# A change to a kernel

A Trainium2 kernel in raw Bass. Each change is traced through the code before it is run; then its result is given, and at the end why.

## The inputs

From the reference program:

~~~python
D_MODEL = 1024
BATCH = 1
SEQ = 256
DEPTH = 1
HG_HEADS = 4
HG_DK = 128
HG_DV = 128
HG_KEY_WIDTH = HG_HEADS * HG_DK
HG_WIDTH = HG_HEADS * HG_DV
HG_CHUNK = 64
MB_HEADS = 8
MB_DH = 64
MB_WIDTH = MB_HEADS * MB_DH
MB_BLOCK = 256
MB_TOPK = 3
MB_QCHUNK = 16
REL_BUCKETS = 32
REL_MAX_DIST = 128
N_GROUPS = 4
EXPERTS_PER_GROUP = 8
N_EXPERTS = N_GROUPS * EXPERTS_PER_GROUP
TOP_K = 2
EXPERT_HIDDEN = 512
MOE_BLOCK = 128
DN_ALPHA = (2.0 * DEPTH) ** 0.25
DN_BETA = (8.0 * DEPTH) ** -0.25
NORM_EPS = 1e-5
IN_SIZES = (HG_KEY_WIDTH, HG_KEY_WIDTH, HG_WIDTH, HG_WIDTH, MB_WIDTH, MB_WIDTH, MB_WIDTH, D_MODEL, D_MODEL)
IN_COLS = sum(IN_SIZES)
DEPTH_2 = 2
N_MIXERS = 4
N_META = 16
Q_BLOCK = 128
EPS = 1e-6
POOL_WINDOWS = (2, 4, 8, 16)
N_POOL_GROUPS = len(POOL_WINDOWS)
POOL_GROUP = D_MODEL // N_POOL_GROUPS
N_HEADS = 16
HEAD_DIM = D_MODEL // N_HEADS
MLA_HEADS = 16
MLA_Q_RANK = 384
MLA_KV_RANK = 256
MLA_NOPE = 64
MLA_ROPE = 32
MLA_V = 64
ROPE_THETA = 10000.0
def setup_inputs(seed=0):
    out = dict(first_inputs(seed))
    for name, value in second_inputs(seed + 1).items():
        if name != "x":
            out[name + "_2"] = value
    return out
def setup_inputs(seed=0):
    import zlib
    import numpy as np
    out = dict(_drawn_inputs(seed))
    spreads = {}
    factors = {'b_in': 3.787,
     'lb_logits': 5.752,
     'hg_norm_g': 3.24,
     'rel_bias': 3.893,
     'b_group': 4.096,
     'b_expert': 7.213,
     'ln2_b': 13.742,
     'norm_mix_2': 3.107,
     'norm_ffn_2': 3.443,
     'pool_scale_2': 3.699,
     'final_norm_2': 8.03}
    for name, (base, spread) in spreads.items():
        noise = np.random.default_rng([zlib.crc32(name.encode()), seed]).standard_normal(out[name].shape)
        drawn = base * np.exp(spread * noise) if base else spread * noise
        out[name] = __import__('jax').numpy.asarray(drawn.astype(out[name].dtype))
    for name, factor in factors.items():
        out[name] = (out[name] * factor).astype(out[name].dtype)
    return out
~~~

## The kernel

This version passes the check below. Parts that the changes do not touch are left out, as marked.

~~~python
import math
import numpy as np
import concourse.bass as bass
from concourse import mybir
F32 = mybir.dt.float32
F32R = mybir.dt.float32r
U32 = mybir.dt.uint32
I32 = mybir.dt.int32
ALU = mybir.AluOpType
ACT = mybir.ActivationFunctionType
AX = mybir.AxisListType.X
D = 1024
S = 256
NMETA = 16
L = S + NMETA
DFF = 2816
ALPHA = 2.0 ** 0.25
CAP = 64
NE = 32
OVR = S - CAP
NROWS = NE * CAP + NE * OVR
FAR = 1.0e6
CM = {}
_at = 0
for _n, _w in (("ident", 128), ("trineg", 128), ("negones", 128), ("ones", 128), ("ustrict", 128),
               ("masks", 8 * 128), ("iota", 256), ("inv", 16), ("iota4", 4), ("iota32", 32)):
    CM[_n] = (_at, _w)
    _at += _w
CMW = _at
PC = {}
_at = 0
for _n, _w in (("b_in", 44), ("lb", 8), ("hgn", 4), ("nm", 16), ("nf", 16), ("ps", 8), ("fn", 8)):
    PC[_n] = (_at, _w)
    _at += _w
PCW = _at
def shape_constants():
    p = np.arange(128)
    cm = np.zeros((128, CMW), np.float32)
    def put(name, a):
        o, w = CM[name]
        cm[:, o:o + w] = a
    put("ident", np.eye(128))
    put("trineg", -(p[:, None] >= p[None, :]).astype(np.float32))
    put("negones", -1.0)
# ... lines 45 to 47 left out
    for m in (64, 32, 16, 8, 4, 2, 1):
        same = (p[:, None] // (2 * m)) == (p[None, :] // (2 * m))
        masks.append(same & (p[:, None] % (2 * m) < m) & (p[None, :] % (2 * m) >= m))
    masks.append(np.eye(128, dtype=bool))
    put("masks", np.concatenate(masks, 1).astype(np.float32))
    put("iota", np.arange(256)[None, :])
    put("inv", 1.0 / (np.arange(16) + 1.0)[None, :])
    put("iota4", np.arange(4)[None, :])
# ... lines 56 to 64 left out
    return cm, hot, scan
class Queue:
    def __init__(self, eng, sem):
        self.eng, self.sem, self.n, self.seen = eng, sem, 0, {}
    def wait(self, *tokens):
        for t in tokens:
            if t is not None and self.seen.get(t[0].name, 0) < t[1]:
                self.seen[t[0].name] = t[1]
                self.eng.wait_ge(t[0], t[1])
    def go(self, f):
        self.n += 1
        f(self.eng).then_inc(self.sem, 1)
        return self.sem, self.n
    def quiet(self, f):
        f(self.eng)
def build(nc, t, out):
    sems = []
    def sem(name):
        s = nc.alloc_semaphore(name)
        sems.append(s)
        return s
    pe, act, dve, pool, sp = (Queue(q, sem(n)) for q, n in (
        (nc.tensor, "s_pe"), (nc.scalar, "s_act"), (nc.vector, "s_dve"), (nc.gpsimd, "s_pool"), (nc.sync, "s_sp")))
    dma_count = {}
    def dma(q, dst, src, s, **kw):
        dma_count[s.name] = dma_count.get(s.name, 0) + 16
        q.quiet(lambda e: e.dma_start(dst, src, **kw).then_inc(s, 16))
        return s, dma_count[s.name]
    base = (nc.sbuf_base + 63) // 64 * 64
    KB = 1024
    def sb(name, cols, at, dt=F32, rows=128):
        return nc.alloc_sbuf_tensor_at(name, [rows, cols], dt, offset=base + at)
    def view(x, off, dims, p0=0, rows=128):
        a = x[:, :]
        w = a.ap[0][0]
        return bass.AP(tensor=a.tensor, offset=p0 * w + off, ap=[[w, rows]] + [list(v) for v in dims])
    PS = nc.alloc_psum_tensor("PS", [128, 4096], F32)
    def bank(b, off, *dims, p0=0, rows=128):
        return view(PS, 512 * b + off, dims, p0, rows)
    free = [None] * 8
    def mm(o, a, b, start, stop, last=False, **kw):
        f = lambda e: e.matmul(o, a, b, start=start, stop=stop, **kw)
        return pe.go(f) if last else pe.quiet(f)
    RN, HN = 6, 3
    raw = [sb(f"raw{i}", 2048, 8 * KB * i) for i in range(RN)]
    hi = [sb(f"hi{i}", 2048, 48 * KB + 8 * KB * i, F32R) for i in range(HN)]
    lo = [sb(f"lo{i}", 2048, 72 * KB + 8 * KB * i, F32R) for i in range(HN)]
    cm = sb("cm", CMW, 96 * KB)
    pc = sb("pc", PCW, 96 * KB + 7936)
    small = sb("small", 128, 96 * KB + 7936 + 512)
    A0 = 105 * KB
    def con(name, off=0, w=None, p0=0, rows=128):
        o, cw = CM[name]
        return view(cm, o + off, [[1, w or cw]], p0, rows)
    def par(name, i=0, w=1):
        return view(pc, PC[name][0] + i, [[1, w]])
    units = []
    def tcols(w, rows, c0, n):
        return w[rows[0]:rows[1], c0:c0 + n].rearrange("(c p) n -> p c n", p=128)
    win = t["w_in"]
    for nm in ("f", "q", "i", "mq", "mk", "mv", "g"):
        c0 = {"q": 0, "f": 512, "i": 1024, "g": 1536, "mq": 2048, "mk": 2560, "mv": 3072}[nm]
        for j in range(2):
            units.append((nm, j, tcols(win, (0, D), c0 + 256 * j, 256), 256, 8))
    for nm, c0 in (("ga", 3584), ("gb", 4608)):
        for j in range(4):
            units.append((nm, j, tcols(win, (0, D), c0 + 256 * j, 256), 256, 8))
    for nm in ("w_proj_a", "w_proj_b"):
        for j in range(2):
            units.append((nm, j, tcols(t[nm], (0, 512), 512 * j, 512), 512, 4))
    for j in range(4):
        units.append(("w_out", j, tcols(t["w_out"], (0, D), 256 * j, 256), 256, 8))
    def gu(e):
        for j in range(4):
            units.append(("gu", (e, j), tcols(t["w_gate_up"][e], (256 * j, 256 * j + 256), 0, 1024), 1024, 2))
    def dn(e):
        for j in range(2):
            units.append(("dn", (e, j), tcols(t["w_down"][e], (256 * j, 256 * j + 256), 0, 1024), 1024, 2))
    for e in range(NE):
        gu(e)
        if e:
            dn(e - 1)
    dn(NE - 1)
    def ffn_units(i):
        for f in range(11):
            units.append(("fg", (i, f), tcols(t["ffn_w_gate"][i], (0, D), 256 * f, 256), 256, 8))
            units.append(("fu", (i, f), tcols(t["ffn_w_up"][i], (0, D), 256 * f, 256), 256, 8))
        for c in range(4):
            for k in range(3):
                n = 8 if k < 2 else 6
                units.append(("fd", (i, c, k), tcols(t["ffn_w_down"][i], (1024 * k, 1024 * k + 128 * n), 256 * c, 256), 256, n))
    for g in range(4):
        units.append(("pw", g, tcols(t["pool_w"][g], (0, 256), 0, 256), 256, 2))
    ffn_units(0)
    for j in range(12):
        units.append(("qkv", j, tcols(t["sb_w_qkv"], (0, D), 256 * j, 256), 256, 8))
    for j in range(4):
        units.append(("wo", j, tcols(t["sb_w_o"], (0, D), 256 * j, 256), 256, 8))
    ffn_units(1)
    NU = len(units)
    s_raw = [sem(f"s_raw{i}") for i in range(RN)]
    loaded, hi_tok, lo_tok, used = {}, {}, {}, {}
    def load(i):
        if i >= NU:
            return
        _, _, src, n, c = units[i]
        if i >= RN:
            sp.wait(hi_tok[i - RN], lo_tok[i - RN])
        loaded[i] = dma(sp, view(raw[i % RN], 0, [[n, c], [1, n]]), src, s_raw[i % RN])
    state = {"prepped": 0, "next": 0}
    def prep():
# ... lines 176 to 181 left out
        hf = view(hi[i % HN], 0, [[1, n * c]]).bitcast(F32)
        act.wait(loaded[i], used.get(i - HN))
        hi_tok[i] = act.go(lambda e: e.copy(h, r))
        q = pool if kind == "dn" and units[i][1][1] == 0 else dve
        q.wait(loaded[i], hi_tok[i], used.get(i - HN))
        lo_tok[i] = q.go(lambda e: e.tensor_tensor(l, r, hf, ALU.subtract))
        load(i + RN)
    class Unit:
        pass
    def take(kind, tag):
        i = state["next"]
        state["next"] += 1
        assert units[i][0] == kind and units[i][1] == tag, (units[i][:2], kind, tag)
        while state["prepped"] <= min(i + 2, NU - 1):
            prep()
        pe.wait(hi_tok[i], lo_tok[i])
        u = Unit()
        n = units[i][3]
        u.i = i
        u.h = lambda k, c0, w: view(hi[i % HN], n * k + c0, [[1, w]])
        u.l = lambda k, c0, w: view(lo[i % HN], n * k + c0, [[1, w]])
        return u
    def release(u, tok):
        used[u.i] = tok
    def stationary_w(u, o, m, ks, xh, xl, start=True, stop=True):
        for n, k in enumerate(ks):
            a, b = start and n == 0, stop and n == len(ks) - 1
            mm(o, u.h(n, 128 * m, 128), xh(k), a, False)
            mm(o, u.h(n, 128 * m, 128), xl(k), False, False)
            tok = mm(o, u.l(n, 128 * m, 128), xh(k), False, b, last=(n == len(ks) - 1))
        return tok
    def moving_w(u, o, c0, w, ks, xh, xl, start=True, stop=True):
        for n, k in enumerate(ks):
            a, b = start and n == 0, stop and n == len(ks) - 1
            mm(o, xh(k), u.h(n, c0, w), a, False)
            mm(o, xl(k), u.h(n, c0, w), False, False)
            tok = mm(o, xh(k), u.l(n, c0, w), False, b, last=(n == len(ks) - 1))
        return tok
    at = A0
    def area(name, cols, dt=F32, rows=128):
        nonlocal at
        x = sb(name, cols, at, dt, rows)
        at += 4 * cols
        return x
    XH, XL = area("XH", 2048, F32R), area("XL", 2048, F32R)
    QT, BT, KT, VA, GT = (area(n, 1024) for n in ("QT", "BT", "KT", "VA", "GT"))
    MQ, MK, MV = (area(n, 1024) for n in ("MQ", "MK", "MV"))
    SGA, SGB = area("SGA", 2048), area("SGB", 2048)
    D0, D1 = area("D0", 1024), area("D1", 1024)
    at -= 4096
    SL = area("SL", 1024)
    QE, KE = area("QE", 1024), area("KE", 1024)
    AA0, AA1 = area("AA0", 1024), area("AA1", 512)
    TT = [area(f"TT{i}", 512) for i in range(2)]
    PT = area("PT", 768)
    rowp = area("rowp", 1060 , rows=1)
    assert at <= 207 * KB, at
    SCN = sb("SCN", 1024, A0 + 4 * (2048 * 2 + 1024 * 8 + 4096 + 1024))
    xraw = sb("xraw", 2048, A0 + 4 * (2048 * 2 + 1024 * 8))
    hot = sb("hot", 384, A0 + 4 * (2048 * 3 + 1024 * 8), rows=33)
    rbs = sb("rbs", 8, A0 + 4 * (2048 * 3 + 1024 * 8) + 1536, rows=33)
    wtab = sb("wtab", 384, A0 + 4 * (2048 * 3 + 1024 * 8) + 1600, rows=8)
    d_tab = nc.dram_tensor("d_tab", (8, 384), F32).ap()
    d_y = nc.dram_tensor("d_y", (NE * CAP, D), F32).ap()
    s_x, s_c, s_p, s_r, s_scn, s_hot, s_xt = (sem(n) for n in ("s_x", "s_c", "s_p", "s_r", "s_scn", "s_hot", "s_xt"))
    tx = dma(sp, xraw[:, :], t["xT"], s_x)
    load(0)
    tp = dma(act, pc[:, :], t["pc"], s_p)
    tr = dma(act, rowp[:, :], t["rows"], s_r)
    tcm = dma(act, cm[:, :], t["cm"], s_c)
    load(1)
    dma(act, rbs[:, :], t["rb"], s_hot)
    thot = dma(act, hot[:, :], t["hot"], s_hot)
    tscn = dma(act, SCN[:, :], t["scan"], s_scn)
    load(2)
    load(3)
    load(4)
    load(5)
    act.wait(tx)
    txh = act.go(lambda e: e.copy(XH[:, :], xraw[:, :]))
    dve.wait(tx, txh)
    txl = dve.go(lambda e: e.tensor_tensor(XL[:, :], xraw[:, :], XH[:, :].bitcast(F32), ALU.subtract))
    xh = lambda k: view(XH, 256 * k, [[1, 256]])
    xl = lambda k: view(XL, 256 * k, [[1, 256]])
    xht = lambda i: (lambda k: view(XH, 256 * k + 128 * i, [[1, 128]]))
    xlt = lambda i: (lambda k: view(XL, 256 * k + 128 * i, [[1, 128]]))
    sm = lambda o, w=1: view(small, o, [[1, w]])
    dve.wait(tp)
    a0 = dve.go(lambda e: e.tensor_tensor(sm(0, 4), par("lb", 0, 4), par("lb", 4, 4), ALU.max))
    dve.wait(a0)
    dve.go(lambda e: e.tensor_tensor(sm(4, 4), par("lb", 0, 4), sm(0, 4), ALU.subtract))
# ... lines 273 to 283 left out
    LB, OLB = 24, 28
    dve.go(lambda e: e.memset(QE[:, :], 0.0))
    tz = dve.go(lambda e: e.memset(KE[:, :], 0.0))
    s_tab = sem("s_tab")
    s_tt = [sem("s_tt0"), sem("s_tt1")]
    pe.wait(thot)
    tk = mm(bank(7, 0, [1, 384], rows=8), rbs[:, :], hot[:, :], True, True, last=True)
# ... lines 291 to 296 left out
    def toeplitz(pair, q):
        return dma(q, view(TT[pair % 2], 0, [[256, 2], [1, 256]]),
                   bass.AP(tensor=d_tab.tensor, offset=768 * pair, ap=[[1, 128], [384, 2], [1, 256]]), s_tt[pair % 2])
    tt_tok = {0: toeplitz(0, pool), 1: toeplitz(1, pool)}
    nproj = [0]
    def project_t(nm, j, evac):
        b = nproj[0] % 3
        nproj[0] += 1
        u = take(nm, j)
        pe.wait(free[b], txh, txl)
        for m in range(2):
            tok = stationary_w(u, bank(b, 256 * m, [1, 256]), m, range(8), xh, xl)
        release(u, tok)
        free[b] = evac(b, tok)
    def project_n(nm, j, row, evac):
        b = nproj[0] % 3
        nproj[0] += 1
        u = take(nm, j)
        pe.wait(free[b], txh, txl, tr, tcm)
        for i in range(2):
            o = bank(b, 256 * i, [1, 256])
            mm(o, con("ones", p0=0, rows=1), view(rowp, row + 256 * j, [[1, 256]], rows=1), True, False)
            tok = moving_w(u, o, 0, 256, range(8), xht(i), xlt(i), start=False)
        release(u, tok)
        free[b] = evac(b, tok)
    fk = {}
    def evac_f(j):
        def f(b, tok):
            act.wait(tok, tp, nb)
            for m in range(2):
                h = 2 * j + m
                act.go(lambda e: e.activation(view(BT, 256 * h, [[1, 256]]), bank(b, 256 * m, [1, 256]), ACT.Sigmoid, bias=par("b_in", 4 + h)))
                r = act.go(lambda e: e.activation(view(KT, 256 * h, [[1, 256]]), bank(b, 256 * m, [1, 256]), ACT.Sigmoid, bias=sm(32 + h), scale=-1.0))
                dve.wait(r, tlb)
                fk["k", h] = dve.go(lambda e: e.tensor_scalar(view(KT, 256 * h, [[1, 256]]), view(KT, 256 * h, [[1, 256]]), sm(OLB + h), None, ALU.mult))
                fk["f", h] = dve.go(lambda e: e.tensor_scalar(view(BT, 256 * h, [[1, 256]]), view(BT, 256 * h, [[1, 256]]), sm(OLB + h), sm(LB + h), ALU.mult, ALU.add))
            return r
        return f
    def evac_act(dst, bcol, func, key):
        def f(b, tok):
            act.wait(tok, tp)
            for m in range(2):
                r = act.go(lambda e, m=m: e.activation(dst(m), bank(b, 256 * m, [1, 256]), func, bias=par("b_in", bcol + m)))
            fk[key] = r
            return r
        return f
    def evac_tok(dst, key):
        def f(b, tok):
            dve.wait(tok)
            r = dve.go(lambda e: e.tensor_copy(dst, bank(b, 0, [256, 2], [1, 256])))
            fk[key] = r
            return r
        return f
# ... lines 350 to 357 left out
    DE = [D0, D1]
    LV = [128, 64, 32, 16, 8, 4, 2, 1, 0]
# ... lines 360 to 434 left out
    for nm, c0, dst in (("mq", 16, MQ), ("mk", 20, MK)):
# ... lines 436 to 452 left out
    for h in range(4):
        dve.wait(fk["g", h // 2])
        fk["gn"] = dve.go(lambda e, h=h: e.tensor_scalar(view(GT, 256 * h, [[1, 256]]), view(GT, 256 * h, [[1, 256]]), par("hgn", h), None, ALU.mult))
    def gate(nm, j, c0, dst):
        project_t(nm, j, evac_act(lambda m: view(dst, 256 * (2 * j + m), [[1, 256]]), c0 + 2 * j, ACT.Sigmoid, (nm, j)))
    OT = sb("OT", 1024, A0 + 4 * (2048 * 2 + 1024 * 8 + 4096))
    SQ = QE
    OAH = sb("OAH", 1024, A0 + 4 * (2048 * 2), F32R)
    OAL = sb("OAL", 1024, A0 + 4 * (2048 * 2 + 1024), F32R)
    OBH = sb("OBH", 1024, A0 + 4 * (2048 * 2 + 2048), F32R)
    OBL = sb("OBL", 1024, A0 + 4 * (2048 * 2 + 3072), F32R)
# ... lines 464 to 498 left out
    def moba_scores(g):
# ... lines 500 to 505 left out
        x = TT[g % 2]
        dve.wait(r, tt_tok[g], moba["sl"], moba["pt"][0], moba["pt"][1])
        r0 = dve.go(lambda e: e.scalar_tensor_tensor(view(SL, 0, [[384, 2], [1, 128]]), bank(3, 0, [512, 2], [1, 128]), 0.125,
                                                     view(x, 127, [[256, 2], [-1, 128]]), ALU.mult, ALU.add))
# ... lines 510 to 565 left out
    MXH = sb("MXH", 2048, A0, F32R)
    MXL = sb("MXL", 2048, A0 + 8192, F32R)
    xdone = used[state["next"] - 1]
    mix = {}
    for w, src, sg, need in (("w_proj_a", (OAH, OAL), SGA, (toh, tol)), ("w_proj_b", (OBH, OBL), SGB, moba["hl"])):
# ... lines 571 to 594 left out
    LG = sb("LG", 1024, A0 + 56 * KB)
    LBT = sb("LBT", 1024, A0 + 60 * KB)
    s_ln, s_ln2 = sem("s_ln"), sem("s_ln2")
    def bcast_row(q, dst, src, s_ln):
        return dma(q, dst[:, :], bass.AP(tensor=src.tensor, offset=src.offset, ap=[[0, 128], [1, 1024]]), s_ln)
    act_last_sg = mix["b", 1]
# ... lines 601 to 614 left out
    X1 = sb("X1", 2048, A0 + 16 * KB)
    X1H = sb("X1H", 2048, A0, F32R)
    X1L = sb("X1L", 2048, A0 + 8 * KB, F32R)
    RTR = sb("RTR", 1024, A0 + 24 * KB)
    ST = sb("ST", 64, A0 + 28 * KB)
# ... lines 620 to 640 left out
    for i in range(2):
        dve.wait(mix["o", i], txt)
        r = dve.go(lambda e, i=i: e.scalar_tensor_tensor(view(X1, 1024 * i, [[1, 1024]]), view(xtok, 1024 * i, [[1, 1024]]), ALPHA,
                                                         bank(4 + 2 * i, 0, [1, 1024]), ALU.mult, ALU.add))
        free[4 + 2 * i] = free[5 + 2 * i] = r
        x1_tok.append(layer_norm(i, X1, LG, LBT, r, tln))
    wout_done = used[state["next"] - 1]
    X1T = sb("X1T", 2048, A0 + 32 * KB)
    WR = sb("WR", 288, A0 + 40 * KB)
    s_wr = sem("s_wr")
    act.wait(*x1_tok)
    twr = dma(act, WR[:, :], t["wr"], s_wr)
    for i in range(2):
        pe.wait(x1_tok[i])
        pe.wait(free[2 * i], free[2 * i + 1])
        for k in range(8):
            r = pe.go(lambda e, i=i, k=k: e.transpose(bank(2 * i, 128 * k, [1, 128]), view(X1, 1024 * i + 128 * k, [[1, 128]]), con("ident"))) \
                if k == 7 else pe.quiet(lambda e, i=i, k=k: e.transpose(bank(2 * i, 128 * k, [1, 128]), view(X1, 1024 * i + 128 * k, [[1, 128]]), con("ident")))
        act.wait(r)
        free[2 * i] = free[2 * i + 1] = act.go(lambda e, i=i: e.copy(view(X1T, 128 * i, [[256, 8], [1, 128]]), bank(2 * i, 0, [128, 8], [1, 128])))
    pe.wait(twr, free[0], free[2], free[4], tr)
    for i in range(2):
        o = bank(4, 64 * i, [1, 36])
        mm(o, con("ones", rows=1), view(rowp, 1024, [[1, 36]], rows=1), True, False)
        for k in range(8):
            r = mm(o, view(X1T, 256 * k + 128 * i, [[1, 128]]), view(WR, 36 * k, [[1, 36]]), False, k == 7, last=(k == 7))
    act.wait(wout_done, *x1_tok)
    tx1h = act.go(lambda e: e.copy(X1H[:, :], X1[:, :]))
    rt = lambda o, *d: view(RTR, o, list(d))
    LGT, GP, GM, GI, EXP, OH, EM, ES, V8, I8, EF, O0, O1, OS, RK, RKM, CNT, RA, DST, ROW, TMP = \
        0, 72, 88, 104, 120, 128, 136, 200, 216, 232, 250, 256, 320, 384, 448, 512, 576, 640, 648, 656, 664
    UI = sb("UI", 64, A0 + 28 * KB + 256, U32)
    dve.wait(r)
    r0 = dve.go(lambda e: e.tensor_copy(rt(LGT, [36, 2], [1, 36]), bank(4, 0, [64, 2], [1, 36])))
    free[4] = r0
    r = dve.go(lambda e: e.memset(rt(GP, [1, 16]), -3.0e38))
    dve.wait(r, r0)
    r = dve.go(lambda e: e.tensor_copy(rt(GP, [8, 2], [1, 4]), rt(LGT, [36, 2], [1, 4])))
    dve.wait(r)
    for i in range(2):
        r = dve.go(lambda e, i=i: e.max(rt(GM + 8 * i, [1, 8]), rt(GP + 8 * i, [1, 8])))
    dve.wait(r)
    for i in range(2):
        r = dve.go(lambda e, i=i: e.max_index(view(UI, 8 * i, [[1, 8]]), rt(GM + 8 * i, [1, 8]), rt(GP + 8 * i, [1, 8])))
    r2 = dve.go(lambda e: e.tensor_tensor(rt(TMP, [4, 2], [1, 4]), rt(GP, [8, 2], [1, 4]), rt(GM, [8, 2], [0, 4]), ALU.subtract))
    act.wait(r2)
    re = act.go(lambda e: e.activation(rt(TMP, [1, 8]), rt(TMP, [1, 8]), ACT.Exp))
    dve.wait(r)
    r = dve.go(lambda e: e.tensor_copy(rt(GI, [1, 2]), view(UI, 0, [[8, 2]])))
    dve.wait(r)
    r = dve.go(lambda e: e.tensor_tensor(rt(OH, [4, 2], [1, 4]), view(cm, CM["iota4"][0], [[0, 2], [1, 4]]), rt(GI, [1, 2], [0, 4]), ALU.is_equal))
    dve.wait(r)
    r = dve.go(lambda e: e.tensor_tensor(rt(EM, [32, 2], [8, 4], [1, 8]), rt(LGT + 4, [36, 2], [8, 4], [1, 8]), rt(OH, [4, 2], [1, 4], [0, 8]), ALU.mult))
    dve.wait(r)
    r = dve.go(lambda e: e.tensor_reduce(rt(ES, [8, 2], [1, 8]), rt(EM, [32, 2], [1, 8], [8, 4]), AX, ALU.add))
    dve.wait(r)
    for i in range(2):
        r = dve.go(lambda e, i=i: e.max(rt(V8 + 8 * i, [1, 8]), rt(ES + 8 * i, [1, 8])))
    dve.wait(r)
    for i in range(2):
        r = dve.go(lambda e, i=i: e.max_index(view(UI, 16 + 8 * i, [[1, 8]]), rt(V8 + 8 * i, [1, 8]), rt(ES + 8 * i, [1, 8])))
    dve.wait(r)
    r = dve.go(lambda e: e.tensor_copy(rt(EF, [2, 2], [1, 2]), view(UI, 16, [[8, 2], [1, 2]])))
    dve.wait(r)
    r = dve.go(lambda e: e.scalar_tensor_tensor(rt(EF, [2, 2], [1, 2]), rt(GI, [1, 2], [0, 2]), 8.0, rt(EF, [2, 2], [1, 2]), ALU.mult, ALU.add))
    dve.wait(r)
    for a, o in ((0, O0), (1, O1)):
        r = dve.go(lambda e, a=a, o=o: e.tensor_tensor(rt(o, [32, 2], [1, 32]), view(cm, CM["iota32"][0], [[0, 2], [1, 32]]), rt(EF + a, [2, 2], [0, 32]), ALU.is_equal))
    dve.wait(r)
    ros = dve.go(lambda e: e.tensor_tensor(rt(OS, [1, 64]), rt(O0, [1, 64]), rt(O1, [1, 64]), ALU.add))
    pe.wait(ros, free[5])
    mm(bank(5, 0, [1, 32]), con("ustrict"), rt(OS, [1, 32]), True, True)
    mm(bank(5, 32, [1, 32]), con("ones"), rt(OS, [1, 32]), True, False)
    mm(bank(5, 32, [1, 32]), con("ustrict"), rt(OS + 32, [1, 32]), False, True)
    mm(bank(5, 64, [1, 32]), con("ones"), rt(OS, [1, 32]), True, False)
    r = mm(bank(5, 64, [1, 32]), con("ones"), rt(OS + 32, [1, 32]), False, True, last=True)
    GW = 700
    dve.wait(re)
    dve.go(lambda e: e.tensor_reduce(rt(GW, [1, 2]), rt(TMP, [4, 2], [1, 4]), AX, ALU.add))
    rd = dve.go(lambda e: e.tensor_tensor(rt(GW + 2, [1, 2]), rt(V8 + 1, [8, 2]), rt(V8, [8, 2]), ALU.subtract))
    act.wait(rd)
    rd = act.go(lambda e: e.activation(rt(GW + 2, [1, 2]), rt(GW + 2, [1, 2]), ACT.Exp))
    dve.wait(rd)
    rd = dve.go(lambda e: e.tensor_scalar(rt(GW + 4, [1, 2]), rt(GW + 2, [1, 2]), 1.0, None, ALU.add))
    dve.wait(rd)
    rd = dve.go(lambda e: e.tensor_tensor(rt(GW + 4, [1, 2]), rt(GW + 4, [1, 2]), rt(GW, [1, 2]), ALU.mult))
    dve.wait(rd)
    rd = dve.go(lambda e: e.reciprocal(rt(GW + 6, [1, 2]), rt(GW + 4, [1, 2])))
    dve.wait(rd)
    tw = dve.go(lambda e: e.tensor_tensor(rt(GW + 8, [1, 2]), rt(GW + 6, [1, 2]), rt(GW + 2, [1, 2]), ALU.mult))
    W0, W1 = GW + 6, GW + 8
    dve.wait(r)
    rr = dve.go(lambda e: e.tensor_copy(rt(RK, [1, 64]), bank(5, 0, [1, 64])))
    rc = dve.go(lambda e: e.tensor_copy(rt(CNT, [1, 32]), bank(5, 64, [1, 32])))
    free[5] = rc
    dve.wait(rr)
    for a, o in ((0, O0), (1, O1)):
        r = dve.go(lambda e, o=o: e.tensor_tensor(rt(RKM, [1, 64]), rt(RK, [1, 64]), rt(o, [1, 64]), ALU.mult))
        dve.wait(r)
        r = dve.go(lambda e, a=a: e.tensor_reduce(rt(RA + a, [2, 2]), rt(RKM, [32, 2], [1, 32]), AX, ALU.add))
        dve.wait(r)
    OV, OD, OVM = 680, 684, 688
    r = dve.go(lambda e: e.tensor_scalar(rt(OV, [1, 4]), rt(RA, [1, 4]), float(CAP), None, ALU.is_ge))
    dve.go(lambda e: e.tensor_scalar(rt(OVM, [1, 4]), rt(RA, [1, 4]), float(CAP), None, ALU.is_lt))
    dve.go(lambda e: e.scalar_tensor_tensor(rt(DST, [1, 4]), rt(EF, [1, 4]), float(CAP), rt(RA, [1, 4]), ALU.mult, ALU.add))
    r = dve.go(lambda e: e.scalar_tensor_tensor(rt(OD, [1, 4]), rt(EF, [1, 4]), float(OVR), rt(RA, [1, 4]), ALU.mult, ALU.add))
    dve.wait(r)
    dve.go(lambda e: e.tensor_tensor(rt(ROW, [1, 4]), rt(DST, [1, 4]), rt(OVM, [1, 4]), ALU.mult))
    r = dve.go(lambda e: e.scalar_tensor_tensor(rt(OD, [1, 4]), rt(OD, [1, 4]), float(-CAP), rt(OV, [1, 4]), ALU.add, ALU.mult))
    dve.wait(r)
    dve.go(lambda e: e.tensor_copy(view(UI, 32, [[1, 4]]), rt(ROW, [1, 4])))
    trow = dve.go(lambda e: e.tensor_copy(view(UI, 36, [[1, 4]]), rt(OD, [1, 4])))
    tdst = dve.go(lambda e: e.scalar_tensor_tensor(rt(DST, [1, 4]), rt(OV, [1, 4]), FAR, rt(DST, [1, 4]), ALU.mult, ALU.add))
    dve.wait(tdst)
    dve.wait(tx1h)
    tx1l = dve.go(lambda e: e.tensor_tensor(X1L[:, :], X1[:, :], X1H[:, :].bitcast(F32), ALU.subtract))
    XS = [sb(f"XS{i}", 4096, A0 + 41 * KB + 16 * KB * i, F32R) for i in range(2)]
    SS = [sb(f"SS{i}", 512, A0 + 73 * KB + 2 * KB * i, F32R) for i in range(2)]
    SF = sb("SF", 512, A0 + 29 * KB)
    DG = sb("DG", 8, A0 + 31 * KB)
    T1 = sb("T1", 1024, A0 + 77 * KB, rows=64)
    G1 = sb("G1", 1024, A0 + 81 * KB, rows=64)
    HM = sb("HM", 512, A0 + 85 * KB, rows=64)
    T2 = sb("T2", 1024, A0 + 87 * KB, rows=64)
    YY = [sb(f"YY{i}", 1024, A0 + 91 * KB + 4 * KB * i, rows=64) for i in range(2)]
    HT = [sb(f"HT{i}", 512, A0 + 32 * KB + 2 * KB * i, F32R) for i in range(2)]
    GB, DB, TB, SB_ = 0, 2, 4, (5, 6)
    xs_tok, xs_free, ss_free = {}, [None, None], [None, None]
    ex = {}
    def select(g):
        x = SS[g % 2]
        pool.wait(tdst, tcm, ss_free[g % 2], ex.get("dg"))
        r = pool.go(lambda e: e.tensor_scalar(view(DG, 0, [[1, 4]]), rt(DST, [1, 4]), float(-256 * g), None, ALU.add))
        pool.wait(r, ex.get("sf"))
        for i in range(2):
            rs = pool.go(lambda e, i=i: e.tensor_scalar(view(SF, 256 * i, [[1, 256]]), con("iota"), view(DG, 2 * i, [[1, 1]]), None, ALU.is_equal))
            r2 = pool.go(lambda e, i=i: e.tensor_scalar(view(x, 256 * i, [[1, 256]]), con("iota"), view(DG, 2 * i + 1, [[1, 1]]), None, ALU.is_equal))
        pool.wait(r2)
        ex["dg"] = r2
        r = pool.go(lambda e: e.tensor_tensor(x[:, :], x[:, :].bitcast(F32), SF[:, :], ALU.add))
        ex["sf"] = r
        ex["sel", g] = r
    def gather(g, ks):
        for k in ks:
            b = SB_[k % 2]
            pe.wait(ex["sel", g], tx1h, tx1l, free[b])
            for half, x in ((0, X1H), (1, X1L)):
                for i in range(2):
                    r = mm(bank(b, 256 * half, [1, 256]), view(x, 1024 * i + 128 * k, [[1, 128]]), view(SS[g % 2], 256 * i, [[1, 256]]),
                           i == 0, i == 1, last=(half == 1 and i == 1))
            act.wait(r, xs_free[g % 2])
            free[b] = act.go(lambda e, b=b, k=k: e.copy(view(XS[g % 2], 512 * k, [[64, 2], [128, 4], [1, 64]]), bank(b, 0, [256, 2], [64, 4], [1, 64])))
            xs_tok[g, k] = free[b]
            if k == 7:
                ss_free[g % 2] = r
    def up(e):
        g = e // 4
        for j in range(4):
            u = take("gu", (e, j))
            if j == 0:
                pe.wait(free[GB], free[GB + 1])
            for kk in range(2):
                k = 2 * j + kk
                pe.wait(xs_tok[g, k])
                x = view(XS[g % 2], 512 * k + 128 * (e % 4), [[1, 128]])
                for c in range(2):
                    o = bank(GB + c, 0, [1, 512])
                    mm(o, x, u.h(kk, 512 * c, 512), k == 0, False)
                    tok = mm(o, x, u.l(kk, 512 * c, 512), False, k == 7, last=(kk == 1 and c == 1))
            release(u, tok)
        if e % 4 == 3:
            xs_free[g % 2] = tok
        act.wait(tok, ex.get("g1"))
        ra = act.go(lambda q: q.copy(T1[:, :], bank(GB, 0, [1, 1024], p0=64, rows=64)))
        dve.wait(ra, ex.get("hm"))
        r = dve.go(lambda q: q.tensor_tensor(G1[:, :], bank(GB, 0, [1, 1024], rows=64), T1[:, :], ALU.add))
        free[GB] = free[GB + 1] = ex["g1"] = r
        act.wait(r)
        r = act.go(lambda q: q.activation(view(T1, 0, [[1, 512]], rows=64), view(G1, 0, [[1, 512]], rows=64), ACT.Silu))
        dve.wait(r, ex.get("tr"))
        ex["hm"] = ex["g1"] = dve.go(lambda q: q.tensor_tensor(HM[:, :], view(T1, 0, [[1, 512]], rows=64), view(G1, 512, [[1, 512]], rows=64), ALU.mult))
    def turn(e):
        pe.wait(ex["hm"], free[TB])
        for k in range(4):
            f = lambda q, k=k: q.transpose(bank(TB, 64 * k, [1, 64]), view(HM, 128 * k, [[1, 128]], rows=64), con("ident", w=64, rows=64))
            r = pe.go(f) if k == 3 else pe.quiet(f)
        ex["tr"] = r
        x = HT[e % 2]
        act.wait(r, ex.get(("down", e - 2)))
        ra = act.go(lambda q: q.copy(view(x, 0, [[128, 4], [1, 64]]), bank(TB, 0, [64, 4], [1, 64])))
        dve.wait(ra, ex.get(("down", e - 2)))
        rb = dve.go(lambda q: q.tensor_tensor(view(x, 64, [[128, 4], [1, 64]]), bank(TB, 0, [64, 4], [1, 64]), view(x, 0, [[128, 4], [1, 64]]).bitcast(F32), ALU.subtract))
        free[TB] = rb
        ex["ht", e] = (ra, rb)
    s_y = [sem("s_y0"), sem("s_y1")]
    y_tok = {}
    def down(e):
        x = HT[e % 2]
        for j in range(2):
            u = take("dn", (e, j))
            if j == 0:
                pe.wait(free[DB], free[DB + 1], *ex["ht", e])
            for kk in range(2):
                k = 2 * j + kk
                for c in range(2):
                    o = bank(DB + c, 0, [1, 512])
                    s = view(x, 128 * k, [[1, 128]])
                    mm(o, s, u.h(kk, 512 * c, 512), k == 0, False)
                    tok = mm(o, s, u.l(kk, 512 * c, 512), False, k == 3, last=(kk == 1 and c == 1))
            release(u, tok)
        ex["down", e] = tok
        act.wait(tok, ex.get("t2"))
        ra = act.go(lambda q: q.copy(T2[:, :], bank(DB, 0, [1, 1024], p0=64, rows=64)))
        dve.wait(ra, y_tok.get(e - 2))
        y = YY[e % 2]
        r = dve.go(lambda q: q.tensor_tensor(y[:, :], bank(DB, 0, [1, 1024], rows=64), T2[:, :], ALU.add))
        free[DB] = free[DB + 1] = ex["t2"] = r
        pool.wait(r)
        y_tok[e] = dma(pool, d_y[CAP * e:CAP * (e + 1), :], y[:, :], s_y[e % 2])
    act.wait(*[free[4], rd])
    select(0)
    gather(0, range(8))
    for e in range(NE):
        g = e // 4
        if e % 4 == 0 and g + 1 < 8:
            select(g + 1)
        up(e)
        if e:
            down(e - 1)
        if g + 1 < 8:
            gather(g + 1, (2 * (e % 4), 2 * (e % 4) + 1))
        turn(e)
    down(NE - 1)
    RR = [sb(f"RR{i}", 1024, A0 + 41 * KB + 4 * KB * i) for i in range(4)]
    LG2 = sb("LG2", 1024, A0 + 57 * KB)
    LB2 = sb("LB2", 1024, A0 + 61 * KB)
    tln_q = sp
    ln2_wait = used[max(k for k in used if units[k][0] == "gu")]
    s_g = [sem(f"s_g{i}") for i in range(4)]
    pool.wait(trow, y_tok[NE - 2], y_tok[NE - 1], ln2_wait)
    bcast_row(pool, LG2, t["ln2_g"], s_ln2)
    tln2 = bcast_row(pool, LB2, t["ln2_b"], s_ln2)
    rr_tok = []
    for n in range(4):
        dma_count[s_g[n].name] = 16
        pool.quiet(lambda e, n=n: e.indirect_dma_start(RR[n][:, :], None, d_y, bass.IndirectOffsetOnAxis(ap=view(UI, 32 + n, [[1, 1]]), axis=0)).then_inc(s_g[n], 16))
        rr_tok.append((s_g[n], 16))
    X2 = X1
    x2_tok = []
    for i in range(2):
        o = view(X1, 1024 * i, [[1, 1024]])
        dve.wait(rr_tok[2 * i], tw)
        r = dve.go(lambda e, i=i: e.tensor_scalar(RR[2 * i][:, :], RR[2 * i][:, :], rt(W0 + i, [1, 1]), None, ALU.mult))
        dve.wait(r, rr_tok[2 * i + 1])
        r = dve.go(lambda e, i=i: e.scalar_tensor_tensor(RR[2 * i][:, :], RR[2 * i + 1][:, :], rt(W1 + i, [1, 1]), RR[2 * i][:, :], ALU.mult, ALU.add))
        dve.wait(r)
        r = dve.go(lambda e, i=i, o=o: e.scalar_tensor_tensor(o, o, ALPHA, RR[2 * i][:, :], ALU.mult, ALU.add))
        x2_tok.append(layer_norm(i, X1, LG2, LB2, r, tln2))
    HH = sb("HH", 8 * L, A0 + 34 * KB + 2048)
    HW = 8 * L * 4
    assert HW == 8704
    AH = sb("AH", 8 * L + 128, A0, F32R)
    AL = sb("AL", 8 * L + 128, A0 + HW + 512, F32R)
    o2 = A0 + 2 * (HW + 512)
    HH = sb("HH2", 8 * L, o2 + 6 * KB)
    assert o2 + 6 * KB >= A0 + 24 * KB
    o2 += 6 * KB + HW
    RS = sb("RS", L, o2)
    o2 += 4 * L
    AF = sb("AF", 8 * L, o2)
    o2 += HW
    FH = sb("FH", 22 * L, o2, F32R)
    FL = sb("FL", 22 * L, o2 + 88 * L, F32R)
    F2 = [sb(f"F2{i}", 2 * L, o2 + 2 * 88 * L + 8 * L * i) for i in range(2)]
    assert o2 + 2 * 88 * L + 16 * L <= 207 * KB, (o2 + 2 * 88 * L + 16 * L) / KB
    s_m = sem("s_m")
    pool.wait(*x2_tok)
    tmeta = dma(pool, view(HH, 0, [[L, 8], [1, NMETA]]), t["metaT"].rearrange("p (c n) -> p c n", c=8), s_m)
    hh_tok = [tmeta]
    for i in range(2):
        pe.wait(x2_tok[i])
        pe.wait(free[2 * i], free[2 * i + 1])
        for k in range(8):
            f = lambda e, i=i, k=k: e.transpose(bank(2 * i, 128 * k, [1, 128]), view(X1, 1024 * i + 128 * k, [[1, 128]]), con("ident"))
            r = pe.go(f) if k == 7 else pe.quiet(f)
        act.wait(r, x2_tok[1])
        free[2 * i] = free[2 * i + 1] = act.go(lambda e, i=i: e.copy(view(HH, NMETA + 128 * i, [[L, 8], [1, 128]]), bank(2 * i, 0, [128, 8], [1, 128])))
        hh_tok.append(free[2 * i])
    dve.wait(r)
    dve.go(lambda e: e.memset(view(AH, 8 * L, [[1, 128]]).bitcast(F32), 0.0))
# ... lines 931 to 933 left out
    def rms(gname, gi, ready, afree):
        act.wait(*ready)
        act.wait(*afree)
        for half in range(2):
            r = act.go(lambda e, half=half: e.activation(hc(AF, 4 * half, 4), hc(HH, 4 * half, 4), ACT.Square))
            pe.wait(r, free[7])
            for k in range(4 * half, 4 * half + 4):
                tk = mm(bank(7, 0, [1, L]), con("ones"), hc(AF, k), k == 0, k == 7, last=(k == 7))
        dve.wait(tk)
        r = dve.go(lambda e: e.tensor_scalar(RS[:, :], bank(7, 0, [1, L]), 1.0 / D, 1e-6, ALU.mult, ALU.add))
# ... lines 944 to 953 left out
    def halves(toks, wfree):
        out = []
        act.wait(*wfree)
        dve.wait(*wfree)
        for c in range(0, 8, 4):
            act.wait(toks[c + 3])
            rh = act.go(lambda e, c=c: e.copy(hc(AH, c, 4), hc(AF, c, 4)))
            dve.wait(rh)
            rl = dve.go(lambda e, c=c: e.tensor_tensor(hc(AL, c, 4), hc(AF, c, 4), hc(AH, c, 4).bitcast(F32), ALU.subtract))
            out += [(rh, rl)] * 4
        return out
    A1T = rms("nm", 0, hh_tok, ())
    PW = sb("PW", 8 * L, A0 + 2 * (HW + 512) + 6 * KB + 2 * HW + 4 * L)
    PB = sb("PB", 8 * L, A0 + 2 * (HW + 512) + 6 * KB + 3 * HW + 4 * L)
# ... lines 968 to 972 left out
        src, dst = AF, PW
# ... lines 974 to 1065 left out
    WA = 432
    BA, BE, BS = ([sb(f"{n}{i}", WA, o3 + 4 * WA * (3 * i + j)) for i in range(2)] for j, n in enumerate(("BA", "BE", "BS")))
# ... lines 1068 to 1100 left out
    TL = ((128, 0, 272, 0), (128, 128, 144, 272), (16, 256, 16, 416))
    att = {}
    o_tok = {}
    def att_scores(h):
# ... lines 1105 to 1112 left out
        A, E, P = BA[w], BE[w], BS[w]
# ... lines 1114 to 1130 left out
    def mask(x, tok):
        pool.wait(tok)
        for n, _, _, col in TL:
            a = view(x, col, [[1, n]], rows=n)
            r = pool.go(lambda e, a=a, n=n: e.affine_select(out=a, in_=a, compare_op=ALU.is_gt, fill=0.0, base=0, pattern=[[1, n]], channel_multiplier=-1))
        return r
    def att_decay(h):
        b, w = 2 * (h % 2), h % 2
        P = BS[w]
        pe.wait(att["sp", h])
        kw = dict(skip_group_check=True)
        x = lambda i, off, wd: view(P, TL[i][3] + off, [[1, wd]], rows=TL[i][0])
# ... lines 1143 to 1149 left out
        A = BA[w]
# ... lines 1151 to 1156 left out
    def att_out(h):
        w, c = h % 2, h // 2
        bo = 4 + c % 2
        A = BA[w]
# ... lines 1161 to 1197 left out
    OUTB = sb("OUTB", 2048, A0)
    s_o = [sem("s_o0"), sem("s_o1")]
    fin = []
    for i in range(2):
# ... lines 1202 to 1209 left out
        r = q.go(f)
        sp.wait(r)
        fin.append(dma(sp, out[0, 128 * i:128 * (i + 1), :], view(OUTB, 1024 * i, [[1, 1024]]), s_o[i]))
    sp.wait(*fin)
    sp.wait(ttab, y_tok[NE - 1], y_tok[NE - 2])
    assert state["next"] == NU
def layout(inputs):
# ... lines 1217 to 1237 left out
def kernel(**inputs):
    import concourse.bacc as _bacc
    from concourse.bass_utils import run_bass_kernel_spmd as _run
    nc = _bacc.Bacc("TRN2", target_bir_lowering=False, num_devices=1)
    arrays, args = {}, {}
    for name, a in layout(inputs).items():
        arrays[f"in_{name}_dram"] = a
        args[name] = nc.dram_tensor(f"in_{name}_dram", a.shape, mybir.dt.from_np(a.dtype), kind="ExternalInput").ap()
    out = nc.dram_tensor("out_0_dram", (1, S, D), F32, kind="ExternalOutput").ap()
    build(nc, args, out)
    r = _run(nc, [arrays], core_ids=[0])
    return r.results[0]["out_0_dram"]
~~~

## The check

Each version is built for the chip and then run in the instruction-level simulator with its race detector on. The run must end, and the outputs must be finite and agree with the reference within bounds. A version can fail by a data race, a semaphore race, a deadlock, NaN or inf, wrong values, a read of memory that it has not written, or a refusal by the build. The simulator fills memory that was never written with NaN and refuses most reads of bytes that still belong to an earlier tile.

## Change 1, to the kernel above

~~~diff
--- before.py
+++ after.py
@@ -18,7 +18,6 @@
 CAP = 64
 NE = 32
 OVR = S - CAP
-NROWS = NE * CAP + NE * OVR
 FAR = 1.0e6
 CM = {}
 _at = 0
@@ -242,6 +241,7 @@
     rbs = sb("rbs", 8, A0 + 4 * (2048 * 3 + 1024 * 8) + 1536, rows=33)
     wtab = sb("wtab", 384, A0 + 4 * (2048 * 3 + 1024 * 8) + 1600, rows=8)
     d_tab = nc.dram_tensor("d_tab", (8, 384), F32).ap()
+    d_o = nc.dram_tensor("d_o", (NE * OVR, D), F32).ap()
     d_y = nc.dram_tensor("d_y", (NE * CAP, D), F32).ap()
     s_x, s_c, s_p, s_r, s_scn, s_hot, s_xt = (sem(n) for n in ("s_x", "s_c", "s_p", "s_r", "s_scn", "s_hot", "s_xt"))
     tx = dma(sp, xraw[:, :], t["xT"], s_x)
@@ -670,6 +670,7 @@
     LGT, GP, GM, GI, EXP, OH, EM, ES, V8, I8, EF, O0, O1, OS, RK, RKM, CNT, RA, DST, ROW, TMP = \
         0, 72, 88, 104, 120, 128, 136, 200, 216, 232, 250, 256, 320, 384, 448, 512, 576, 640, 648, 656, 664
     UI = sb("UI", 64, A0 + 28 * KB + 256, U32)
+    FLAG, OV, OD, OVM, MAXC = 40, 680, 684, 688, 692
     dve.wait(r)
     r0 = dve.go(lambda e: e.tensor_copy(rt(LGT, [36, 2], [1, 36]), bank(4, 0, [64, 2], [1, 36])))
     free[4] = r0
@@ -739,7 +740,6 @@
         dve.wait(r)
         r = dve.go(lambda e, a=a: e.tensor_reduce(rt(RA + a, [2, 2]), rt(RKM, [32, 2], [1, 32]), AX, ALU.add))
         dve.wait(r)
-    OV, OD, OVM = 680, 684, 688
     r = dve.go(lambda e: e.tensor_scalar(rt(OV, [1, 4]), rt(RA, [1, 4]), float(CAP), None, ALU.is_ge))
     dve.go(lambda e: e.tensor_scalar(rt(OVM, [1, 4]), rt(RA, [1, 4]), float(CAP), None, ALU.is_lt))
     dve.go(lambda e: e.scalar_tensor_tensor(rt(DST, [1, 4]), rt(EF, [1, 4]), float(CAP), rt(RA, [1, 4]), ALU.mult, ALU.add))
@@ -749,7 +749,14 @@
     r = dve.go(lambda e: e.scalar_tensor_tensor(rt(OD, [1, 4]), rt(OD, [1, 4]), float(-CAP), rt(OV, [1, 4]), ALU.add, ALU.mult))
     dve.wait(r)
     dve.go(lambda e: e.tensor_copy(view(UI, 32, [[1, 4]]), rt(ROW, [1, 4])))
-    trow = dve.go(lambda e: e.tensor_copy(view(UI, 36, [[1, 4]]), rt(OD, [1, 4])))
+    r = dve.go(lambda e: e.tensor_copy(view(UI, 36, [[1, 4]]), rt(OD, [1, 4])))
+    dve.wait(r)
+    dve.go(lambda e: e.scalar_tensor_tensor(rt(OD, [1, 4]), rt(OVM, [1, 4]), -FAR, rt(OD, [1, 4]), ALU.mult, ALU.add))
+    r = dve.go(lambda e: e.tensor_reduce(rt(MAXC, [1, 1]), rt(CNT, [1, 32]), AX, ALU.max))
+    dve.wait(r)
+    r = dve.go(lambda e: e.tensor_scalar(rt(MAXC, [1, 1]), rt(MAXC, [1, 1]), float(CAP), None, ALU.is_gt))
+    dve.wait(r)
+    trow = dve.go(lambda e: e.tensor_copy(view(UI, FLAG, [[1, 1]]), rt(MAXC, [1, 1])))
     tdst = dve.go(lambda e: e.scalar_tensor_tensor(rt(DST, [1, 4]), rt(OV, [1, 4]), FAR, rt(DST, [1, 4]), ALU.mult, ALU.add))
     dve.wait(tdst)
     dve.wait(tx1h)
@@ -793,6 +800,7 @@
             xs_tok[g, k] = free[b]
             if k == 7:
                 ss_free[g % 2] = r
+                ex["last_gather"] = r
     def up(e):
         g = e // 4
         for j in range(4):
@@ -871,21 +879,101 @@
             gather(g + 1, (2 * (e % 4), 2 * (e % 4) + 1))
         turn(e)
     down(NE - 1)
-    RR = [sb(f"RR{i}", 1024, A0 + 41 * KB + 4 * KB * i) for i in range(4)]
-    LG2 = sb("LG2", 1024, A0 + 57 * KB)
-    LB2 = sb("LB2", 1024, A0 + 61 * KB)
-    tln_q = sp
-    ln2_wait = used[max(k for k in used if units[k][0] == "gu")]
+    RR = [sb(f"RR{i}", 1024, A0 + 4 * KB * i) for i in range(4)]
+    LG2 = sb("LG2", 1024, A0 + 77 * KB)
+    LB2 = sb("LB2", 1024, A0 + 81 * KB)
     s_g = [sem(f"s_g{i}") for i in range(4)]
-    pool.wait(trow, y_tok[NE - 2], y_tok[NE - 1], ln2_wait)
+    pool.wait(trow, y_tok[NE - 2], y_tok[NE - 1], ex["last_gather"], ex["t2"])
+    rr_tok = []
+    for n in range(4):
+        pool.quiet(lambda e: e.indirect_dma_start(RR[n][:, :], None, d_y, bass.IndirectOffsetOnAxis(ap=view(UI, 32 + n, [[1, 1]]), axis=0)).then_inc(s_g[n], 16))
+        rr_tok.append((s_g[n], 16))
     bcast_row(pool, LG2, t["ln2_g"], s_ln2)
     tln2 = bcast_row(pool, LB2, t["ln2_b"], s_ln2)
-    rr_tok = []
-    for n in range(4):
-        dma_count[s_g[n].name] = 16
-        pool.quiet(lambda e, n=n: e.indirect_dma_start(RR[n][:, :], None, d_y, bass.IndirectOffsetOnAxis(ap=view(UI, 32 + n, [[1, 1]]), axis=0)).then_inc(s_g[n], 16))
-        rr_tok.append((s_g[n], 16))
-    X2 = X1
+    s_ov = [sem(f"s_ov_{n}") for n in ("pe", "act", "dve", "pool", "sp")]
+    s_ow, s_oy, s_og = sem("s_ow"), sem("s_oy"), [sem(f"s_og{i}") for i in range(4)]
+    before = [(q.sem, q.n) for q in (pe, act, dve, pool)] + rr_tok + [tln2]
+    engines = (nc.tensor, nc.scalar, nc.vector, nc.gpsimd, nc.sync)
+    for q in (pe, act, dve, pool, sp):
+        q.wait(trow)
+    over = nc.values_load(view(UI, FLAG, [[1, 1]], rows=1).bitcast(I32), min_val=0, max_val=1)
+    with nc.If(over > 0):
+        ope, oact, odve, opool, osp = (Queue(q, x) for q, x in zip(engines, s_ov))
+        for q in (ope, oact, odve, opool, osp):
+            q.wait(*before)
+        GUW = sb("GUW", 8192, A0 + 41 * KB)
+        DNW = sb("DNW", 4096, A0 + 85 * KB)
+        XG = sb("XG", 1536, A0 + 32 * KB)
+        OS_ = sb("OS_", 384, A0 + 73 * KB)
+        OT_ = sb("OT_", 512, A0 + 75 * KB)
+        OG = sb("OG", 512, A0 + 38 * KB)
+        OY = sb("OY", 512, A0 + 29 * KB)
+        OX = sb("OX", 192, A0 + 31 * KB)
+        nc.all_engine_barrier()
+        with nc.Fori(0, NE) as ei:
+            ope, oact, odve, opool, osp = (Queue(q, x) for q, x in zip(engines, s_ov))
+            nd = [0]
+            def odma(q, dst, src, s_, n):
+                q.eng.dma_start(dst, src).then_inc(s_, 16)
+                return s_, n
+            odma(osp, view(GUW, 0, [[1024, 8], [1, 1024]]), t["w_gate_up"][bass.ds(ei, 1)].rearrange("o (c p) n -> p (o c) n", p=128), s_ow, 16)
+            w_tok = odma(osp, view(DNW, 0, [[1024, 4], [1, 1024]]), t["w_down"][bass.ds(ei, 1)].rearrange("o (c p) n -> p (o c) n", p=128), s_ow, 32)
+            for i in range(2):
+                sl = view(OS_, OVR * i, [[1, OVR]])
+                r = odve.go(lambda e: e.tensor_scalar(sl, con("iota", w=OVR), rt(OD + 2 * i, [1, 1]), None, ALU.is_equal))
+                r = odve.go(lambda e: e.tensor_scalar(view(OX, 0, [[1, OVR]]), con("iota", w=OVR), rt(OD + 2 * i + 1, [1, 1]), None, ALU.is_equal))
+                odve.wait(r)
+                ts = odve.go(lambda e: e.tensor_tensor(sl, sl, view(OX, 0, [[1, OVR]]), ALU.add))
+                odve.wait(ts)
+            odve.go(lambda e: e.tensor_scalar(rt(OD, [1, 4]), rt(OD, [1, 4]), float(-OVR), None, ALU.add))
+            def omm(o, a, b, start, stop):
+                return ope.go(lambda e: e.matmul(o, a, b, start=start, stop=stop))
+            ope.wait(ts)
+            rg = None
+            for k in range(8):
+                ope.wait(rg)
+                for i in range(2):
+                    r = omm(bank(0, 0, [1, OVR]), view(X1, 1024 * i + 128 * k, [[1, 128]]), view(OS_, OVR * i, [[1, OVR]]), i == 0, i == 1)
+                oact.wait(r)
+                rg = oact.go(lambda e: e.copy(view(XG, OVR * k, [[1, OVR]]), bank(0, 0, [1, OVR])))
+            ope.wait(rg, w_tok)
+            ry = None
+            for s0, w in ((0, 128), (128, 64)):
+                for c in range(2):
+                    for k in range(8):
+                        r = omm(bank(1 + c, 0, [1, 512], rows=w), view(XG, OVR * k + s0, [[1, w]]), view(GUW, 1024 * k + 512 * c, [[1, 512]]), k == 0, k == 7)
+                oact.wait(r)
+                r = oact.go(lambda e: e.activation(view(OG, 0, [[1, 512]], rows=w), bank(1, 0, [1, 512], rows=w), ACT.Silu))
+                odve.wait(r)
+                r = odve.go(lambda e: e.tensor_tensor(view(OG, 0, [[1, 512]], rows=w), view(OG, 0, [[1, 512]], rows=w), bank(2, 0, [1, 512], rows=w), ALU.mult))
+                ope.wait(r)
+                for k in range(4):
+                    r = ope.go(lambda e: e.transpose(bank(3, w * k, [1, w]), view(OG, 128 * k, [[1, 128]], rows=w), con("ident", w=w, rows=w)))
+                odve.wait(r)
+                r = odve.go(lambda e: e.tensor_copy(view(OT_, 0, [[1, 4 * w]]), bank(3, 0, [1, 4 * w])))
+                ope.wait(r)
+                for c in range(2):
+                    for k in range(4):
+                        r = omm(bank(4, 0, [1, 512], rows=w), view(OT_, w * k, [[1, w]]), view(DNW, 1024 * k + 512 * c, [[1, 512]]), k == 0, k == 3)
+                    odve.wait(r, ry)
+                    r = odve.go(lambda e: e.tensor_copy(view(OY, 0, [[1, 512]], rows=w), bank(4, 0, [1, 512], rows=w)))
+                    ope.wait(r)
+                    osp.wait(r)
+                    nd[0] += 16
+                    ry = odma(osp, d_o[bass.ds(ei * OVR + s0, w), 512 * c:512 * c + 512], view(OY, 0, [[1, 512]], rows=w), s_oy, nd[0])
+            osp.wait(ry)
+            nc.all_engine_barrier(sems_to_clear=range(s_ov[0].num, s_ov[4].num + 1))
+            for q, x in ((osp, s_ow), (osp, s_oy)):
+                q.eng.sem_clear(x)
+            nc.all_engine_barrier()
+        odve = Queue(nc.vector, s_ov[2])
+        for n in range(4):
+            ro = sb(f"RO{n}", 1024, A0 + 41 * KB + 4 * KB * n)
+            nc.gpsimd.indirect_dma_start(ro[:, :], None, d_o, bass.IndirectOffsetOnAxis(ap=view(UI, 36 + n, [[1, 1]]), axis=0)).then_inc(s_og[n], 16)
+            nc.vector.wait_ge(s_og[n], 16)
+            r = odve.go(lambda e: e.copy_predicated(RR[n][:, :], rt(OV + n, [0, 1024]).bitcast(U32), ro[:, :]))
+        odve.wait(r)
+        nc.all_engine_barrier()
     x2_tok = []
     for i in range(2):
         o = view(X1, 1024 * i, [[1, 1024]])
~~~

### Trace

1. Hunks in order.
 - `NROWS` goes.
 - DRAM tensor `d_o` (6144 x 1024) is added.
 - `FLAG, OV, OD, OVM, MAXC = 40, 680, 684, 688, 692` is set early, and the later `OV, OD, OVM` line goes.
 - The DVE chain gains an update of `OD`, a maximum over `CNT`, a compare with 64, and a copy into `UI` column 40. `trow` moves to that copy.
 - `ex["last_gather"]` is recorded.
 - `RR` moves to A0..A0+16 KB, and `LG2`/`LB2` to A0+77 and A0+81 KB. The pool waits change and the gathers go before the row broadcasts.
 - 11 semaphores, a flag load on the engines and an `nc.If(over > 0)` body follow. The body uses PSUM banks 0 to 4 and new SBUF names, and ends in `copy_predicated`.

2. Do the new columns collide inside `RTR`? `TMP` is 664..671, `OV` 680..683, `OD` 684..687, `OVM` 688..691, `MAXC` 692. `GW` starts at 700 and its last pair ends at 709. `UI` has 64 columns, used at 0..31 and 32..39, so 40 is free.

3. DVE chain. The copy of `OD` into `UI` 36..39 is followed by `dve.wait(r)` before `OD` is rewritten. `OVM` was written earlier on DVE, and each DVE instruction adds one to `s_dve`, so a wait for a later count covers it. `MAXC` is written, waited on, rewritten in place, waited on, then copied. `CNT` comes from `rc`, and later waits in the `RA` loop exceed its count. The VectorE accepts fp32 inputs and a U32 output in SBUF, the same kind of conversion as the `UI` row copies. `tdst` reads `OV` and `DST`, both covered by earlier waits.

4. Does moving `trow` lose the row indices? `UI` 32..35 is written before it on DVE, and `s_dve` reaching the new count requires every earlier increment. The gathers therefore see the rows.

5. `RR` over `X1H` (A0..8 KB) and `X1L` (8..16 KB). Their last readers are the selection matmuls of group 7, in `gather(7, (6, 7))` at e = 27. With k = 7, `r` is the last matmul with `half == 1 and i == 1`, and it becomes `last_gather`. Pool waits on it. The Trainium skill's TensorE page states that matmuls complete in program order, so the unincremented ones before it are covered as well. The DVE reader of `X1H` is `tx1l`, which the gather had already waited on. `X1` itself begins at A0+16 KB and `RR[3]` ends there exactly.

6. `LG2` (77..81 KB) lies over `T1` and `LB2` (81..85) over `G1`. Last trip, e = 31: `ra` copies into `T1`, DVE makes `G1`, ACT applies Silu into `T1`, and DVE reads both for `HM`. Then `down(31)` sets `ex["t2"]`, a later DVE count. Pool waits on it, which covers the readers. `HM` at 85 KB and `T2` at 87 KB are untouched. The dropped `ln2_wait` guarded `XS` at 41..73 KB, where the unconditional code no longer writes at this point.

7. Gathers: `RR[n]` and `32 + n` sit in a lambda without a bound `n`, but `quiet` calls it immediately, so 0, 1, 2, 3 are used. Each semaphore gets 16 from one DMA, and `rr_tok` holds 16. The deleted `dma_count` line only kept a Python total. `d_y` is fully written: `y_tok[30]` and `y_tok[31]` cover each parity semaphore's whole total.

8. Is the body entered? Flag is 1 only if some expert's count exceeds 64. Before the change, an assignment with rank >= 64 had its `ROW` multiplied by `OVM` = 0 and its `DST` pushed out by `FAR`, so it took row 0 of `d_y`, an unrelated expert output. Such a version would almost surely disagree with the reference. It passes on these inputs, so counts should stay at or below 64 and the body should be skipped, though still built.

9. Body layout, for the build. `GUW` is 32 KB at 41..73, `OS_` 1.5 KB at 73, `OT_` 2 KB at 75..77, `DNW` 16 KB at 85..101, `XG` 6 KB at 32..38, `OG` 2 KB at 38..40, `OY` 29..31, `OX` 31..31.75. With A0 at 105 KB the top is 206 KB = 210944 bytes beyond base; the passing limit is 207 KB = 211968. It fits by 1024 bytes.

10. Body operands. Matmul outputs are at most 512 fp32 columns in one bank. The transposes write 4 x 128 = 512 columns of bank 3, or 256 for w = 64. The `OG` product has one SBUF and one PSUM input. Nothing puts PSUM on pool or DMA. `copy_predicated` takes a zero-step U32 view of `OV`, where 1.0 is nonzero and 0.0 is zero. Loop semaphores: `s_ow` reaches 32 and `s_oy` 64 per trip. SP waits for the final `ry` before the barrier, and the clears lie between two barriers. The loop body makes fresh `Queue` objects with counts from 0, consistent with that clearing.

11. If skipped, are main counts intact? Of the kernel's own semaphores the body increments `s_ov`, `s_ow`, `s_oy` and `s_og` only, so `s_pe`, `s_dve` and the rest agree with their Python counts in both paths.

12. Flag read against later writes. Every queue executes `q.wait(trow)` before the load, so the value is ready. `FLAG` is at A0+28 KB+256+160, which is column 1128 of `HH` (based at A0+24 KB). The metadata DMA writes 1088..1103 in that stretch and misses it. The ACT copy for i = 0 writes 1104..1231 and covers it. PE, ACT and DVE loads precede that copy through their own queues and the transpose and `x2_tok` waits. The loads on SP and pool have no printed token that ACT waits on. Whether the conditional joins the engines, or the load is an access the detector tracks, is not shown, and the Trainium skill does not say. In time those two loads fall well before the gathered rows are combined, normalised, transposed and copied. This stays open as a risk, not a proven race.

13. Later reuse of moved areas. `AH` and `AL` cover `RR`. The DVE memset follows transposes that waited on `x2_tok`, and ACT also waited `x2_tok[1]`, after every `RR` read. `PW` and `PB` end below 60 KB. `FL` reaches `LG2`, but only after `rms`, downstream of `x2_tok`. `layer_norm` is partly left out, yet it receives `tln2`, the full total of the shared `s_ln2`.

14. No definite fault appears on the skipped path. The riskiest new access is the gather into `RR[0..3]` over `X1H`/`X1L`, closed by `pool.wait(trow, y_tok[NE - 2], y_tok[NE - 1], ex["last_gather"], ex["t2"])`. Remaining doubt is the SP and pool flag reads of step 12, then builder acceptance of the register-indexed body. The forecast is a pass.

Verdict before the run: it passes the check (chance of passing: 73 in 100).

### Result

The version failed with a data race.

~~~text
RaceCondition: Single-core race (core 0)
WRITE(HH2_8119) without proper synchronization with prior op READ(UI_2521) which is SP_sequencer instruction #462, but this WRITE is only synchronized with SP_sequencer instructions through #449.
Prior Instruction I-7711 :  SP TensorLoad out=[R[SP_tmp_load_UI_2521_7706]] in=[dt.int32@UI_2521_set+40:[[64, 1], [1, 1]]] 
Current Instruction I-8140 : ACT TensorCopy wait:S[s_dve]>=533 out=[dt.float32@HH2_8119_set+16:[[2176, 128], [272, 8], [1, 128]]] in=[dt.float32@PS_set:[[4096, 128], [1, 1024]]]  update:S[s_act]++1
~~~

## Trying a fix

Step 12 found this: SP #462 (I-7711) reads `UI` column 40, and ACT I-8140 writes `HH2` over it, synchronised with SP only through #449. Pool's load has the same gap. A private flag tile outside later overlays cures all five loads without new waits.

~~~diff
--- before.py
+++ after.py
@@ -671,5 +671,6 @@
         0, 72, 88, 104, 120, 128, 136, 200, 216, 232, 250, 256, 320, 384, 448, 512, 576, 640, 648, 656, 664
     UI = sb("UI", 64, A0 + 28 * KB + 256, U32)
-    FLAG, OV, OD, OVM, MAXC = 40, 680, 684, 688, 692
+    FLG = sb("FLG", 8, A0 - 256, U32)
+    OV, OD, OVM, MAXC = 680, 684, 688, 692
     dve.wait(r)
     r0 = dve.go(lambda e: e.tensor_copy(rt(LGT, [36, 2], [1, 36]), bank(4, 0, [64, 2], [1, 36])))
@@ -757,5 +758,5 @@
     r = dve.go(lambda e: e.tensor_scalar(rt(MAXC, [1, 1]), rt(MAXC, [1, 1]), float(CAP), None, ALU.is_gt))
     dve.wait(r)
-    trow = dve.go(lambda e: e.tensor_copy(view(UI, FLAG, [[1, 1]]), rt(MAXC, [1, 1])))
+    trow = dve.go(lambda e: e.tensor_copy(view(FLG, 0, [[1, 1]]), rt(MAXC, [1, 1])))
     tdst = dve.go(lambda e: e.scalar_tensor_tensor(rt(DST, [1, 4]), rt(OV, [1, 4]), FAR, rt(DST, [1, 4]), ALU.mult, ALU.add))
     dve.wait(tdst)
@@ -897,5 +898,5 @@
     for q in (pe, act, dve, pool, sp):
         q.wait(trow)
-    over = nc.values_load(view(UI, FLAG, [[1, 1]], rows=1).bitcast(I32), min_val=0, max_val=1)
+    over = nc.values_load(view(FLG, 0, [[1, 1]], rows=1).bitcast(I32), min_val=0, max_val=1)
     with nc.If(over > 0):
         ope, oact, odve, opool, osp = (Queue(q, x) for q, x in zip(engines, s_ov))
~~~

`small` ends at 107264 bytes and `A0` is 107520, so the 32-byte `FLG` at `A0 - 256` fits the gap, and no printed tile overlaps it. The DVE copy still precedes every load through `trow`; counts are unchanged. A left-out allocation in that gap is unlikely. The remaining risk is another fault that this race stopped from showing, in the moved `RR` or `LG2` areas, whose printed waits look complete. Chance of passing: 85 in 100.

The patched version passed the check.

The run confirms that the flag tile removes the reported race and that no later fault shows in the check; the patched version was not run on a chip. The patch cures the fault by taking the loaded word out from under `HH`. It adds no wait and keeps the overflow body; by step 8 these inputs probably skip that body, so the pass says little about it. Pool's load moves with SP's, though no message named it. The three hunks were run together, and none was run alone. No other printed line needs the same mend.

## Why change 1 failed

A load into a register is a read like any other: an instruction that overwrites the word must be ordered after that read on each loading engine, by its own program order or by waits that lead, directly or through other engines, to something after the read. The Trainium skill's page "Trainium Architecture — The Big Picture" calls unsynchronized access by independent engines a real hazard. Before the change no engine loaded a word of `UI` into a register. The row indices in `UI` were read by the gathers, whose tokens `rr_tok` reach the copy through `x2_tok`.

A late SP would branch on activation bits. Whether SP can lag that far on a chip, or the real branch joins the engines, is not run, so harm there is unclear.

The trace in hindsight. Step 12 reached the exact pair and then let it go. It put elapsed time in place of order: "In time those two loads fall well before the gathered rows are combined". It also left room for an unseen join at the conditional, and step 14 turned that doubt into a pass. Step 12's "not a proven race" and step 14's "No definite fault appears on the skipped path" are the false conclusions.

The printed waits pointed to the fault. The copy's dependencies run through `rr_tok`, `tln2`, `x2_tok` and PE. `tln2` and the gathers were issued on pool before its own load, and none of these tokens comes from SP after its load. `tmeta` follows pool's load, but the copy does not wait for it. Pool's load was therefore likely unordered too.

Among the other counts, the 206 KB top in step 9, the `s_ow` and `s_oy` totals in step 10 and the overlaps of steps 5, 6 and 13 hold.

To carry over. When a change adds a register load of an SBUF word on one or more engines, find the later tensor that reuses those bytes. For each loading engine other than the one that overwrites, require a token ordered after its load that the overwriting instruction waits for, directly or through other waits; or keep the word in bytes that nothing reuses. A long gap in time does not count as such a token.
